# A change to a kernel

A Trainium2 kernel in Tile for eight cores. Each change is traced through the code before it is run; then its result is given, and at the end why.

## The inputs

From the reference program:

~~~python
D_MODEL = 1024
BATCH = 1
SEQ = 512
DEPTH = 2
D_MIX = 1024
MLA_HEADS = 8
QK_NOPE = 64
QK_ROPE = 32
QK_HEAD = QK_NOPE + QK_ROPE
V_HEAD = 64
Q_LORA = 384
KV_LORA = 256
MLA_WIDTH = MLA_HEADS * V_HEAD
ROPE_THETA = 10000.0
Q_BLOCK = 128
POOL_WINDOWS = (2, 4, 8, 16)
POOL_GROUPS = len(POOL_WINDOWS)
POOL_WIDTH = D_MIX - MLA_WIDTH
POOL_GROUP_DIM = POOL_WIDTH // POOL_GROUPS
D_IN = Q_LORA + KV_LORA + QK_ROPE + POOL_WIDTH
D_FF = 2816
EPS = 1e-6
kernel_name = "hybrid_mla_pool_macaron_encoder"
_drawn_inputs = setup_float32
def setup_float32(seed: int = 0) -> dict:
    key = jax.random.key(0)
    ks = jax.random.split(key, 20)
    f32 = jnp.float32
    def w(k, shape, fan_in):
        return jax.random.normal(k, shape, f32) * (fan_in ** -0.5)
    def gain(k, shape):
        return 1.0 + 0.02 * jax.random.normal(k, shape, f32)
    return {
        "x": jax.random.normal(ks[0], (BATCH, SEQ, D_MODEL), f32),
        "ffn1_norm": gain(ks[1], (DEPTH, D_MODEL)),
        "ffn1_w_gu": w(ks[2], (DEPTH, D_MODEL, 2 * D_FF), D_MODEL),
        "ffn1_w_down": w(ks[3], (DEPTH, D_FF, D_MODEL), D_FF),
        "mix_norm": gain(ks[4], (DEPTH, D_MODEL)),
        "w_in": w(ks[5], (DEPTH, D_MODEL, D_IN), D_MODEL),
        "q_lat_norm": gain(ks[6], (DEPTH, Q_LORA)),
        "kv_lat_norm": gain(ks[7], (DEPTH, KV_LORA)),
        "w_uq": w(ks[8], (DEPTH, Q_LORA, MLA_HEADS * QK_HEAD), Q_LORA),
        "w_uk": w(ks[9], (DEPTH, KV_LORA, MLA_HEADS * QK_NOPE), KV_LORA),
        "w_uv": w(ks[10], (DEPTH, KV_LORA, MLA_HEADS * V_HEAD), KV_LORA),
        "q_norm": gain(ks[11], (DEPTH, QK_HEAD)),
        "k_norm": gain(ks[12], (DEPTH, QK_HEAD)),
        "w_pool": w(ks[13], (DEPTH, POOL_GROUPS, POOL_GROUP_DIM, POOL_GROUP_DIM), POOL_GROUP_DIM),
        "pool_scale": gain(ks[14], (DEPTH, POOL_WIDTH)),
        "w_out": w(ks[15], (DEPTH, D_MIX, D_MODEL), D_MIX),
        "ffn2_norm": gain(ks[16], (DEPTH, D_MODEL)),
        "ffn2_w_gu": w(ks[17], (DEPTH, D_MODEL, 2 * D_FF), D_MODEL),
        "ffn2_w_down": w(ks[18], (DEPTH, D_FF, D_MODEL), D_FF),
    }
def setup_float32(seed=0):
    import zlib
    import numpy as np
    out = dict(_drawn_inputs(seed))
    spreads = {}
    factors = {'ffn1_norm': 4.879,
     'mix_norm': 3.926,
     'q_lat_norm': 8.0,
     'kv_lat_norm': 8.0,
     'q_norm': 8.0,
     'k_norm': 8.0,
     'pool_scale': 4.023,
     'ffn2_norm': 6.246}
    for name, (base, spread) in spreads.items():
        noise = np.random.default_rng([zlib.crc32(name.encode()), seed]).standard_normal(out[name].shape)
        drawn = base * np.exp(spread * noise) if base else spread * noise
        out[name] = __import__('jax').numpy.asarray(drawn.astype(out[name].dtype))
    for name, factor in factors.items():
        out[name] = (out[name] * factor).astype(out[name].dtype)
    return out
def setup_inputs():
    return {k: jnp.asarray(v).astype(jnp.bfloat16) for k, v in setup_float32(0).items()}
~~~

## The kernel

This version passes the check below. Parts that the changes do not touch are left out, as marked.

~~~python
import numpy as np
import ml_dtypes
import concourse.bass as bass
from concourse import mybir
ALL = ("core_a", "core_b", "hbm")
BF = mybir.dt.bfloat16
F32 = mybir.dt.float32
F16 = mybir.dt.float16
I32 = mybir.dt.int32
ACT = mybir.ActivationFunctionType
ALU = mybir.AluOpType
AX = mybir.AxisListType
GROUPS = [list(range(8))]
EPS = 1e-6
HID = 352
LAT = {"P": 0.2, "V": 0.13, "S": 0.2, "G": 0.1}
def input_shard_spec():
    return {
        "ffn1_w_down": (None, ALL, None),
        "ffn2_w_down": (None, ALL, None),
        "w_uq": (None, None, ALL),
        "w_uk": (None, None, ALL),
        "w_uv": (None, None, ALL),
        "w_pool": (None, ("core_a", "core_b"), None, "hbm"),
        "pool_scale": (None, ALL),
    }
def _rope_table():
    pos = np.arange(512, dtype=np.float32)
    inv = (10000.0 ** (-np.arange(0, 32, 2, dtype=np.float32) / 32)).astype(np.float32)
    ang = pos[:, None] * inv[None, :]
    c, s = np.cos(ang), np.sin(ang)
    tab = np.concatenate([c, c, -s, s], axis=1).astype(np.float32)
    return np.ascontiguousarray(tab.reshape(4, 128, 64).transpose(1, 0, 2))
def _band_table():
    out = np.zeros((8, 128, 5, 128), np.float32)
    for core in range(8):
# ... lines 37 to 39 left out
        for i in range(512):
            lo, hi = max(i - left, 0), min(i + right + 1, 512)
            full[lo:hi, i] = 1.0 / (hi - lo)
            full[i, i] -= 1.0
        blk = lambda a, b: full[a * 128 : a * 128 + 128, b * 128 : b * 128 + 128]
# ... lines 45 to 47 left out
    def __init__(self):
        self.t = None
class Sched:
    def __init__(self):
        self.free = {"P": 0.0, "V": 0.0, "S": 0.0, "G": 0.0}
        self.threads = []
        self.n = 0
    def spawn(self, gen, t, prio=0):
        ev = Ev()
        self.n += 1
        self._next({"gen": gen, "prio": prio, "n": self.n, "ev": ev}, t, None)
        return ev
    def _next(self, th, t, eng):
        self.now = t + LAT.get(eng, 0.0)
        try:
            th["req"] = th["gen"].send(eng)
        except StopIteration:
            th["ev"].t = self.now
            return
        if isinstance(th["req"], tuple):
            th["req"], th["sp"] = {th["req"][0]: th["req"][1]}, th["req"][2] if len(th["req"]) > 2 else 0
        else:
            th["sp"] = 0
        same = eng == "P" and isinstance(th["req"], dict) and "P" in th["req"]
        th["t"] = t if same else self.now
        self.threads.append(th)
    def run(self):
        while self.threads:
            best = None
            for th in self.threads:
                r = th["req"]
                if isinstance(r, Ev):
                    if r.t is None:
                        continue
                    key = (max(th["t"], r.t), -1, 0, th["n"])
                    eng = None
                elif isinstance(r, float):
                    key, eng = (th["t"] + r, -1, 0, th["n"]), None
                else:
                    eng = min(r, key=lambda e: max(th["t"], self.free[e]) + r[e])
                    key = (max(th["t"], self.free[eng]), th["sp"], th["prio"], th["n"])
                if best is None or key < best[0]:
                    best = (key, th, eng)
            key, th, eng = best
            self.threads.remove(th)
            if eng is None:
                self._next(th, key[0], None)
            else:
                end = key[0] + th["req"][eng]
                self.free[eng] = end
                self._next(th, end, eng)
def kernel(tc, ins, outs):
    nc = tc.nc
    v, s, pe, sp = nc.vector, nc.scalar, nc.tensor, nc.sync
    out = outs[0]
    ident_d = nc.inline_tensor(np.eye(128).astype(ml_dtypes.bfloat16), name="ident_tab")
    rope_d = nc.inline_tensor(_rope_table(), name="rope_tab")
    band_d = nc.inline_tensor(_band_table(), name="band_tab")
    sc = Sched()
    with (
        tc.sbuf_pool(name="const", bufs=1) as cp,
        tc.sbuf_pool(name="wts", bufs=1) as wp,
        tc.sbuf_pool(name="act", bufs=2) as ap,
        tc.sbuf_pool(name="st", bufs=2) as stp,
        tc.psum_pool(name="ps", bufs=1) as pp,
    ):
        def bank(tag, dtype=F32, shape=None):
            return pp.tile(shape or [128, 512], dtype, tag=tag, bufs=1, name="bk" + tag)
        ident = cp.tile([128, 128], BF, name="ident")
        s.dma_start(out=ident[:], in_=ident_d[:, :])
        xrow = [ap.tile([128, 1024], BF, tag=f"fin{j}", bufs=1, name=f"xrow{j}") for j in range(4)]
        sp.dma_start(out=xrow[0][:], in_=ins["x"][0, 0:128, :])
        gsrc = cp.tile([48, 128], BF, name="gsrc")
        for n, key in enumerate(("ffn1_norm", "mix_norm", "ffn2_norm")):
# ... lines 122 to 125 left out
        x0 = cp.tile([128, 4, 128], BF, name="x0")
        id16 = cp.tile([128, 128], F16, name="id16")
        id8 = cp.tile([128, 128], F16, name="id8")
        sel = cp.tile([128, 64], F16, name="sel")
        ones = cp.tile([128, 128], BF, name="ones")
        lones = cp.tile([128, 2], BF, name="lones")
        warm = cp.tile([128, 128], BF, name="warm")
        epsc = cp.tile([128, 2], F32, name="epsc")
        gains = cp.tile([128, 3, 2, 8], F32, name="gains")
        wgu = [wp.tile([128, 8, 2, 384], BF, name=f"wgu{i}") for i in range(3)]
        wdn = [wp.tile([128, 3, 1024], BF, name=f"wdn{i}") for i in range(3)]
# ... lines 137 to 151 left out
        def dn_dmas(f):
            l, key = f // 2, ("ffn1", "ffn2")[f % 2]
            dsrc = ins[key + "_w_down"][l]
            return [
                lambda t=t, k=k: sp.dma_start(out=wdn[f % 3][0:k, t, :], in_=dsrc[t * 128 : t * 128 + k, :])
                for t, k in ((0, 128), (1, 128), (2, 96))
            ]
        rope = cp.tile([128, 4, 64], F32, name="rope")
        band = cp.tile([128, 5, 128], BF, name="band")
        mixw = [{}, {}]
        def mix_dmas(l):
            m, o = mixw[l], []
            def tile(key, shape):
                m[key] = wp.tile(shape, BF, name=f"{key}_{l}")
                return m[key]
            def dma(dst, src, at=None):
                o.append((dst[0:1] if at is None else at, lambda: sp.dma_start(out=dst, in_=src)))
            wic = ins["w_in"][l].rearrange("(c p) n -> p c n", p=128)
            wlt = ins["w_in"][l][:, 0:640].rearrange("(c p) (t n) -> p c t n", p=128, n=128)
            ls = tile("ls", [128, 8, 128])
# ... lines 172 to 175 left out
            row = tile("row", [128, 8, 128])
# ... lines 177 to 198 left out
        def gate(*tiles):
            yield ("G", 0.1)
            for t in tiles:
                nc.gpsimd.memset(t, 0.0)
# ... lines 203 to 216 left out
        def loader():
            for t0, dt, groups in load_plan:
                if t0 > sc.now:
                    yield float(t0 - sc.now)
                for grp in groups:
                    if isinstance(grp, Ev):
                        yield grp
                        continue
                    yield from gate(*[g[0] for g in grp])
                    for g in grp:
                        g[1]()
                    yield float(dt)
        def pairs(items, n):
            return [items[i : i + n] for i in range(0, len(items), n)]
        gud = lambda f: [(wgu[f % 3][0:1, cc * 2, h, 0:1], d) for (cc, h), d in zip(
# ... lines 232 to 241 left out
        def prep_mix(l):
            m = mixw[l]
            E = lambda dv, ds: {"V": dv, "S": ds}
            def ev(e, dst, src, scale=None):
                if e == "S":
                    s.activation(dst, src, ACT.Copy, scale=1.0 if scale is None else scale)
                elif scale is None:
                    v.tensor_copy(dst, src)
                else:
                    v.tensor_scalar(dst, src, scale, None, ALU.mult)
            lg = wp.tile([128, 5], F32, name=f"latgf{l}")
            ev((yield E(0.07, 0.2)), lg[:], m["latg"][:])
            m["uq"] = wp.tile([128, 3, 128], F16, name=f"wuq{l}")
            m["ukv"] = wp.tile([128, 2, 128], F16, name=f"wukv{l}")
# ... lines 256 to 261 left out
            m["ps"] = wp.tile([128, 1], F32, name=f"pscale{l}")
            ev((yield E(0.07, 0.2)), m["ps"][64:128, :], m["psb"][64:128, :])
            g = wp.tile([128, 2, 96], F32, name=f"qkg{l}")
            ev((yield E(0.15, 0.2)), g[:, 0, :], m["qkb"][:, 0, :], 1.0 / 16)
            ev((yield E(0.15, 0.2)), g[:, 1, :], m["qkb"][:, 1, :], float(np.sqrt(96.0)))
            tab = wp.tile([128, 4, 256], F32, name=f"qktab{l}")
# ... lines 268 to 278 left out
        def rsqrt(val, n, o):
            y = stp.tile([128, n], I32, tag=f"rs0_{n}", bufs=4, name="rs0")
            yield ("V", 0.08)
            v.tensor_scalar(y[:], val.bitcast(I32), -0.5, float(0x5F1FFFF9), ALU.mult, ALU.add)
            y = y[:].bitcast(F32)
            for it, (k0, k1) in enumerate(((-0.703952253, 0.703952253 * 2.38924456), (-0.5, 1.5))):
                a = stp.tile([128, n], F32, tag=f"rsa_{n}", bufs=4, name="rsa")
                b = stp.tile([128, n], F32, tag=f"rsb_{n}", bufs=4, name="rsb")
                y1 = stp.tile([128, n], F32, tag=f"rsy_{n}_{it}", bufs=4, name="rsy")
                yield ("V", 0.08)
                v.tensor_tensor(a[:], y, y, ALU.mult)
                yield ("V", 0.08)
                v.scalar_tensor_tensor(b[:], a[:], k0, val, ALU.mult, ALU.mult)
                yield ("V", 0.08)
                v.scalar_tensor_tensor(y1[:], b[:], k1, y, ALU.add, ALU.mult)
                y = y1[:]
            o[0] = y
# ... lines 296 to 304 left out
        def buffer(kind, j):
            if kind in ("aa", "ao"):
                return ap.tile([128, 8, 128], F16, tag="recv", bufs=8, name="recv")
            if kind in ("xm", "xf"):
                return ap.tile([128, 8, 128], F16, tag="xa", bufs=12, name="xa")
            if kind == "la":
                return ap.tile([128, 5, 128], F16, tag=f"la{j}", bufs=1, name="la")
            return ap.tile([128, 8, 128], BF, tag=f"fin{j}", bufs=1, name="fin")
# ... lines 313 to 325 left out
        def broadcast(key, src, out, **pat):
            yield opened[key]
            yield ("G", 0.1)
            dst = cur["buf"].pop(key)
            sem = cur["sem"][key]
            inc = cur["cc"].remote_dma_broadcast_einops(dst[:], src, remote_sem=sem, **pat)
            cur["cc"].wait_inc(sem, inc, acquire=[dst[:]])
            out.append(dst)
            if not cur["buf"]:
                cur["cm"].__exit__(None, None, None)
                open_block()
        def copy(e, dst, src, **kw):
            if e == "S":
                s.activation(dst, src, ACT.Copy, **kw)
            else:
                v.tensor_copy(dst, src)
        xT, xa = {}, {}
        def norm_gather(j, kind, l):
            x = xT[j]
            sq = ap.tile([128, 8, 16], BF, tag=f"sq{j}", bufs=1, name="sq")
            yield ("S", 0.2)
            s.activation(sq[:], x[:], ACT.Square)
            xg = ap.tile([128, 8, 16], F32, tag=f"xg{j}", bufs=1, name="xg")
            g = gains[:, kind, l, :].unsqueeze(2).to_broadcast([128, 8, 16])
            def gained():
                yield gready
                yield ("V", 0.2)
                v.tensor_tensor(xg[:], x[:], g, ALU.mult)
            sc.spawn(gained(), sc.now - 0.15, -1)
            ps = bank(f"a{j}", F32, [128, 16])
            yield ("P", 0.25, -2)
            for c in range(8):
                pe.matmul(ps[:], lhsT=ones[:], rhs=sq[:, c, :], start=(c == 0), stop=(c == 7))
            val = stp.tile([128, 16], F32, tag="val", bufs=4, name="val")
            yield ("V", 0.08)
            v.tensor_scalar(val[:], ps[:], 1.0 / 1024, EPS, ALU.mult, ALU.add)
            o = [None]
            yield from rsqrt(val[:], 16, o)
            xn = ap.tile([128, 8, 16], F16, tag=f"xn{j}", bufs=2, name="xn")
            yield ("V", 0.2)
            v.tensor_tensor(xn[:], xg[:], o[0].unsqueeze(1).to_broadcast([128, 8, 16]), ALU.mult)
            o = []
            key = (("xm", l) if kind == 1 else ("xf", 2 * l + kind // 2), j)
            yield from broadcast(key, xn[:].rearrange("p c r -> p (c r)"), o, repeat="R p f -> S p R f")
            dst = o[0]
            xa[j] = lambda c: dst[:, :, c * 16 : c * 16 + 16]
            yield 1.7
        def first_norm(j):
            xr = xrow[j]
            junk = ap.tile([128, 1024], BF, tag=f"part{j}", bufs=1, name="xjunk")
            ss = stp.tile([128, 1], F32, tag="xss", bufs=4, name="xss")
            yield ("S", 1.0)
            s.activation(junk[:], xr[:], ACT.Square, accum_out=ss[:])
            val = stp.tile([128, 1], F32, tag="xval", bufs=4, name="xval")
            yield ("V", 0.08)
            v.tensor_scalar(val[:], ss[:], 1.0 / 1024, EPS, ALU.mult, ALU.add)
            o = [None]
            yield from rsqrt(val[:], 1, o)
            xs = ap.tile([128, 8, 128], F16, tag="recv", bufs=8, name="xs")
            yield ("V", 0.35)
            v.tensor_scalar(xs[:].rearrange("p c d -> p (c d)"), xr[:], o[0], None, ALU.mult)
            pt = bank(f"a{j}", F16, [128, 8, 128])
            dst = ap.tile([128, 8, 128], F16, tag="xa", bufs=12, name="xa")
            g = gains[:, 0, 0, :]
            yield gready
            evs = []
            def ev_v():
                yield ("V", 0.62)
                v.tensor_tensor(
                    dst[:, 0:4, :], pt[:, 0:4, :], g[:, 0:4].unsqueeze(2).to_broadcast([128, 4, 128]), ALU.mult
                )
            def ev_s():
                for c in range(4, 8):
                    yield ("S", 0.2)
                    s.activation(dst[:, c, :], pt[:, c, :], ACT.Copy, scale=g[:, c : c + 1])
            for hf in range(2):
                yield ("P", 0.45)
                for c in range(hf * 4, hf * 4 + 4):
                    pe.transpose(pt[:, c, :], xs[:, c, :], id16[:])
                evs.append(sc.spawn((ev_v, ev_s)[hf](), sc.now))
            for e in evs:
                yield e
            xa[j] = lambda c: dst[:, c, :]
        def load_xT(j):
            pt = bank(f"b{j}", BF, [128, 128])
            yield ("P", 0.1)
            pe.transpose(pt[:], x0[:, j, :], ident[:])
            t = ap.tile([128, 8, 16], F32, tag=f"xT{j}", bufs=2, name="xT")
            yield ("V", 0.2)
            v.tensor_copy(t[:], pt[:].rearrange("p (r c) -> p c r", c=8))
            xT[j] = t
        def evac_reduce(key, j, mm, dur, idm, pr, last=False, on_pe=True):
            part = ap.tile([128, 8, 8, 16], F16, tag=f"part{j}", bufs=1, name="part")
            evs = []
            def evac(ps, hf, eng):
                e = yield (eng or {"S": 0.48, "V": 0.6})
                src = ps[:].rearrange("p c (S r) -> p S c r", r=16)
                copy(e, part[:, :, hf * 4 : hf * 4 + 4, :], src)
            for hf in range(2):
                ps = bank(("a", "b")[hf] + str(j), F32, [128, 4, 128])
                yield ("P", dur * 4, pr)
                for c in range(4):
                    mm(ps[:, c, :], hf * 4 + c)
                evs.append(sc.spawn(evac(ps, hf, None), sc.now))
            yield evs[0]
            yield evs[1]
            o = []
            yield from broadcast((key, j), part[:].rearrange("p S c r -> p S (c r)"), o, rearrange="R p S f -> S p R f")
            recv = o[0]
            arrive = sc.now + 1.6
            if j not in xT:
                yield from load_xT(j)
            yield float(max(0.0, arrive - sc.now))
            if on_pe:
                red = bank(f"a{j}", F32, [128, 128])
                yield ("P", 0.53, -1)
                for r in range(8):
                    pe.matmul(red[:], lhsT=idm[:], rhs=recv[:, r, :], start=(r == 0), stop=(r == 7))
            else:
                red = ap.tile([128, 128], F32, tag=f"red{j}", bufs=1, name="red")
                yield ("V", 1.14)
                v.tensor_reduce(red[:], recv[:].rearrange("p R f -> p f R"), AX.X, ALU.add)
            k = 8.0 if idm is id8 and not on_pe else 1.0
            yield ("V", 0.2)
            rv = red[:].rearrange("p (c r) -> p c r", c=8)
            if last:
                xo = ap.tile([128, 16, 8], BF, tag=f"xo{j}", bufs=1, name="xo")
                v.scalar_tensor_tensor(xo[:].rearrange("p r c -> p c r"), rv, k, xT[j][:], ALU.mult, ALU.add)
                xT[j] = xo
                return
            xn = ap.tile([128, 8, 16], F32, tag=f"xT{j}", bufs=2, name="xT")
            v.scalar_tensor_tensor(xn[:], rv, k, xT[j][:], ALU.mult, ALU.add)
            xT[j] = xn
        def ffn(f, j, last=False):
            pr = 10 + 10 * f
            w, x = wgu[f % 3], xa[j]
            gp, up = bank(f"a{j}", F32, [128, 3, 128]), bank(f"b{j}", F32, [128, 3, 128])
            th = ap.tile([128, 3, 128], F32, tag="th", bufs=3, name="th")
            sg = ap.tile([128, 3, 128], F32, tag="sg", bufs=3, name="sg")
            h = ap.tile([128, 3, 128], F16, tag=f"h{j}", bufs=1, name="h")
            def silu(t0, t1):
                n = t1 - t0
                yield ("S", 0.05 + 0.105 * n)
                s.activation(th[:, t0:t1], gp[:, t0:t1], ACT.Tanh, scale=0.5)
                yield ("V", 0.06 + 0.135 * n)
                v.scalar_tensor_tensor(sg[:, t0:t1], th[:, t0:t1], 1.0, gp[:, t0:t1], ALU.add, ALU.mult)
                yield ("V", 0.06 + 0.135 * n)
                v.scalar_tensor_tensor(h[:, t0:t1], sg[:, t0:t1], 1.0 / 32, up[:, t0:t1], ALU.mult, ALU.mult)
            evs = []
            for t in range(3):
                for hh, ps in ((0, gp), (1, up)):
                    yield ("P", 0.53, pr)
                    for c in range(8):
                        pe.matmul(
                            ps[:, t, :],
                            lhsT=w[:, c, hh, t * 128 : t * 128 + 128],
                            rhs=x(c),
                            start=(c == 0),
                            stop=(c == 7),
                        )
                if t == 1:
                    evs.append(sc.spawn(silu(0, 2), sc.now))
                if t == 2:
                    evs.append(sc.spawn(silu(2, 3), sc.now))
            yield evs[0]
            yield evs[1]
            if f == 0 and j == 3:
                ffn0_done.t = sc.now
            if j == 1 and f % 2 == 0:
                pgo[f // 2].t = sc.now
            def mm(ps, c):
                for t in range(3):
                    k = 128 if t < 2 else 96
                    pe.matmul(
                        ps,
                        lhsT=wdn[f % 3][0:k, t, c * 128 : c * 128 + 128],
                        rhs=h[0:k, t, :],
                        start=(t == 0),
                        stop=(t == 2),
                    )
            yield from evac_reduce(("aa", f), j, mm, 0.2, id8, pr - 5, last)
        pgo = [Ev(), Ev()]
        mx = []
        for l in range(2):
            d = {"front": [Ev() for _ in range(4)], "prow_ev": [Ev() for _ in range(4)]}
            d["prow"] = wp.tile([128, 4, 128], F16, name=f"prow{l}")
            d["qT"] = wp.tile([128, 4, 128], F16, name=f"qT{l}")
            d["kT"] = wp.tile([128, 4, 128], F16, name=f"kT{l}")
            d["vb"] = wp.tile([128, 4, 66], F16, name=f"vb{l}")
            d["qk"] = wp.tile([128, 4, 2, 97], F16, name=f"qk{l}")
            nc.gpsimd.memset(d["kT"][96:97, :, :], -1.0)
            nc.gpsimd.memset(d["vb"][:, :, 64:65], 1.0)
            mx.append(d)
        def front(l, j):
            m, d, x = mixw[l], mx[l], xa[j]
            lsq = ap.tile([128, 5, 128], BF, tag=f"lsq{j}", bufs=1, name="lsq")
            def prow(zt):
                zr = bank(f"b{j}", F32, [128, 128])
                yield ("P", 0.07, 1)
                pe.matmul(zr[:], lhsT=zt, rhs=id16[:], start=True, stop=True)
                yield ("S", 0.16)
                s.activation(d["prow"][:, j, :], zr[:], ACT.Copy)
            def z(ps, w):
                for c in range(8):
                    pe.matmul(ps, lhsT=w[:, c, :], rhs=x(c), start=(c == 0), stop=(c == 7))
            pr = 18 + 20 * l
            zb = bank(f"b{j}", F32, [128, 2, 128])
            yield ("P", 0.53, pr - 3)
            z(zb[:, 0, :], m["ls"])
            lb = ap.tile([128, 2, 128], F16, tag=f"lb{j}", bufs=1, name="lb")
            e = yield {"S": 0.16, "V": 0.2}
            copy(e, lb[:, 0, :], zb[:, 0, :])
            o = []
            yield from broadcast(
                (("la", l), j), lb[0:80, 0, :], o, repeat="R (t j) f -> S (R j) t f", sizes={"t": 5}
            )
            la = o[0]
            arrive = sc.now + 1.7
            yield ("P", 0.53, pr)
            z(zb[:, 1, :], m["row"])
            e = yield {"S": 0.16, "V": 0.2}
            copy(e, lb[:, 1, :], zb[:, 1, :])
            kpe, zt = lb[:, 0, :], lb[:, 1, :]
            ep = sc.spawn(prow(zt), sc.now)
            yield float(max(0.0, arrive - sc.now))
            def squares():
                yield ("V", 0.4)
                v.tensor_tensor(lsq[:], la[:], la[:], ALU.mult)
            sqd = sc.spawn(squares(), sc.now)
            ph = bank(f"a{j}", F32, [128, 322])
            yield ("P", 0.45, 1)
            for t in range(3):
                pe.matmul(ph[:, 0:128], lhsT=la[:, t, :], rhs=m["uq"][:, t, :], start=(t == 0), stop=(t == 2))
            for t in range(2):
                pe.matmul(ph[:, 192:320], lhsT=la[:, 3 + t, :], rhs=m["ukv"][:, t, :], start=(t == 0), stop=(t == 1))
            pe.matmul(ph[:, 128:192], lhsT=kpe, rhs=sel[:], start=True, stop=True)
            ph_done = sc.now
            yield sqd
            yield ("P", 0.1, 1)
            for o, a, n in ((320, 0, 3), (321, 3, 2)):
                for t in range(n):
                    pe.matmul(
                        ph[:, o : o + 1],
                        lhsT=lsq[:, a + t, :],
                        rhs=lones[:, o - 320 : o - 319],
                        start=(t == 0),
                        stop=(t == n - 1),
                    )
            ss = stp.tile([128, 4], F32, tag="ss", bufs=4, name="ss")
            tq = ap.tile([128, 256], F32, tag="tq", bufs=4, name="tq")
            def sumsq(col, lo, hi):
                junk = ap.tile([128, 96], BF, tag="junk", bufs=4, name="junk")
                yield ("S", 0.25)
                s.activation(junk[:, 0 : hi - lo], ph[:, lo:hi], ACT.Square, accum_out=ss[:, col : col + 1])
            def gainrope():
                yield ("V", 0.34)
                v.tensor_tensor(tq[:], ph[:, 0:256], m["tab"][:, j, :], ALU.mult)
                pv = tq[:, 64:192].rearrange("p (a b) -> p a b", a=2)
                yield ("V", 0.1)
                v.tensor_tensor(pv[:, :, 0:32], pv[:, :, 0:32], pv[:, :, 32:64], ALU.add)
            t0 = ph_done
            eq = [sc.spawn(sumsq(*a), t0) for a in ((1, 128, 160), (2, 192, 256), (0, 0, 96))]
            val = stp.tile([128, 3], F32, tag="val3", bufs=4, name="val3")
            tt = stp.tile([128, 4], F32, tag="tt", bufs=4, name="tt")
            yield ("V", 0.08)
            v.tensor_tensor(tt[:, 0:2], ph[:, 320:322], epsc[:], ALU.add)
            yield ("V", 0.08)
            v.tensor_copy(val[:, 1:2], tt[:, 1:2])
            eg = sc.spawn(gainrope(), sc.now)
            for e in eq:
                yield e
            yield ("V", 0.08)
            v.scalar_tensor_tensor(tt[:, 2:3], ss[:, 1:2], tt[:, 1:2], ss[:, 2:3], ALU.mult, ALU.add)
            yield ("V", 0.08)
            v.scalar_tensor_tensor(val[:, 0:1], tt[:, 0:1], EPS, ss[:, 0:1], ALU.mult, ALU.add)
            yield ("V", 0.08)
            v.scalar_tensor_tensor(val[:, 2:3], tt[:, 1:2], 96.0 * EPS, tt[:, 2:3], ALU.mult, ALU.add)
            o = [None]
            yield from rsqrt(val[:], 3, o)
            r = o[0]
            qk = d["qk"]
            yield eg
            def kscale():
                yield ("V", 0.08)
                v.scalar_tensor_tensor(tt[:, 3:4], r[:, 2:3], tt[:, 1:2], r[:, 1:2], ALU.mult, ALU.mult)
                yield ("V", 0.08)
                v.tensor_scalar(qk[:, j, 1, 64:96], tq[:, 128:160], tt[:, 3:4], None, ALU.mult)
            ek = sc.spawn(kscale(), sc.now)
            def vscale():
                yield ("S", 0.2)
                s.activation(d["vb"][:, j, 0:64], ph[:, 256:320], ACT.Copy, scale=r[:, 1:2])
            def qscale():
                yield ("V", 0.1)
                v.tensor_scalar(qk[:, j, 0, 0:96], tq[:, 0:96], r[:, 0:1], None, ALU.mult)
            eqs = sc.spawn(qscale(), sc.now)
            yield ("S", 0.2)
            s.activation(qk[:, j, 1, 0:64], tq[:, 192:256], ACT.Copy, scale=r[:, 2:3])
            evv = sc.spawn(vscale(), sc.now)
            yield ek
            yield eqs
            yield ep
            pt = bank(f"b{j}", F16, [96, 2, 128])
            yield ("P", 0.14, 1)
            pe.transpose(pt[:, 1, :], qk[:, j, 1, 0:96], id16[:])
            pe.transpose(pt[:, 0, :], qk[:, j, 0, 0:96], id16[:])
            yield ("S", 0.16)
            s.activation(d["kT"][0:96, j, :], pt[:, 1, :], ACT.Copy)
            yield ("V", 0.12)
            v.tensor_copy(d["qT"][0:96, j, :], pt[:, 0, :])
            yield evv
        def attend(l, j):
            m, d = mixw[l], mx[l]
            qk, qT, kT, vb, prow = d["qk"], d["qT"], d["kT"], d["vb"], d["prow"]
            ay = ap.tile([128, 128], F16, tag=f"ay{j}", bufs=1, name="ay")
            def pool():
                pm = bank(f"b{j}", F32, [128, 128])
                terms = [(j, 0 if j == 0 else (2 if j == 3 else 1))]
                if j < 3:
                    terms.append((j + 1, 3))
                if j > 0:
                    terms.append((j - 1, 4))
                yield ("P", 0.2, 3)
                for n, (jj, b) in enumerate(terms):
                    pe.matmul(pm[:], lhsT=prow[:, jj, :], rhs=band[:, b, :], start=(n == 0), stop=(n == len(terms) - 1))
                mxd = ap.tile([128, 128], F16, tag="mxd", bufs=4, name="mxd")
                yield ("S", 0.16)
                s.activation(mxd[:], pm[:], ACT.Copy)
                py = bank(f"b{j}", F32, [128, 128])
                yield ("P", 0.07, 3)
                pe.matmul(py[64:128, :], lhsT=m["pool"][:], rhs=mxd[:], start=True, stop=True)
                yield ("S", 0.25)
                s.activation(ay[64:128, :], py[64:128, :], ACT.Copy, scale=m["ps"][64:128, :])
            pd = sc.spawn(pool(), sc.now, 3)
            ps = bank(f"a{j}", F32, [128, 512])
            yield ("P", 0.27, 2)
            pe.matmul(ps[:], lhsT=qT[0:96, j, :], rhs=kT[0:96, :, :], start=True, stop=True)
            yield ("V", 0.6)
            v.tensor_reduce(qk[:, j, 0, 96:97], ps[:], AX.X, ALU.max)
            pt = bank(f"a{j}", F16, [97, 128])
            yield ("P", 0.07, 1)
            pe.transpose(pt[:], qk[:, j, 0, :], id16[:])
            yield ("V", 0.1)
            v.tensor_copy(qT[96:97, j, :], pt[96:97, :])
            yield pd
            st = bank(f"b{j}", F32, [128, 4, 128])
            yield ("P", 0.27, 1)
            for t in range(4):
                pe.matmul(st[:, t, :], lhsT=kT[0:97, t, :], rhs=qT[0:97, j, :], start=True, stop=True)
            pT = ap.tile([128, 4, 128], F16, tag=f"pT{j}", bufs=1, name="pT")
            yield ("S", 0.48)
            s.activation(pT[:], st[:], ACT.Exp, scale=16.0)
            po = bank(f"a{j}", F32, [128, 65])
            yield ("P", 0.15, 1)
            for t in range(4):
                pe.matmul(po[:], lhsT=pT[:, t, :], rhs=vb[:, t, 0:65], start=(t == 0), stop=(t == 3))
            rc = stp.tile([128, 1], F32, tag="rc", bufs=4, name="rc")
            yield ("V", 0.07)
            v.reciprocal(rc[:], po[:, 64:65])
            av = ap.tile([128, 64], F16, tag="av", bufs=4, name="av")
            yield ("V", 0.12)
            v.tensor_scalar(av[:], po[:, 0:64], rc[:], None, ALU.mult)
            pa = bank(f"a{j}", F16, [64, 128])
            yield ("P", 0.07, 1)
            pe.transpose(pa[:], av[:], id16[:])
            yield ("V", 0.12)
            v.tensor_copy(ay[0:64, :], pa[:])
            def mm(dst, c):
                pe.matmul(dst, lhsT=m["out"][:, c * 128 : c * 128 + 128], rhs=ay[:], start=True, stop=True)
            yield from evac_reduce(("ao", l), j, mm, 0.07, id16, 4)
        gready = Ev()
        def consts():
# ... lines 697 to 700 left out
            v.memset(lones[:, 1:2], 1.0 / 256)
            v.memset(epsc[:, 0:1], 96.0 * EPS)
            v.memset(epsc[:, 1:2], EPS)
            gps = bank("b0", BF, [128, 48])
            yield ("P", 0.1)
            pe.transpose(gps[:], gsrc[:], ident[0:48, 0:48])
# ... lines 707 to 716 left out
        def chunk(j):
# ... lines 718 to 739 left out
            xr = ap.tile([128, 128], BF, tag=f"xr{j}", bufs=1, name="xr")
# ... lines 741 to 756 left out
        def keep_warm(begin, end):
            if begin is not None:
                yield begin
            ps = bank("b0", F32, [128, 128])
            while end.t is None:
                yield ("P", 0.1, 99)
                if end.t is None:
                    pe.matmul(ps[:], lhsT=warm[:], rhs=warm[:], start=True, stop=True)
        def late(gen, t):
            yield t
            yield from gen
        ET = mybir.EngineType
# ... lines 769 to 780 left out
~~~

## The check

Each version is built for the chip and then run in the instruction-level simulator with its race detector on. The run must end, and the outputs must be finite and agree with the reference within bounds. A version can fail by a data race, a semaphore race, a deadlock, NaN or inf, wrong values, a read of memory that it has not written, or a refusal by the build. The simulator fills memory that was never written with NaN and refuses most reads of bytes that still belong to an earlier tile. Tile gives a tile its slot at its first write; tiles of one tag take their slots in the order in which the code first writes them, while other ready work may be reordered; a deadlock over slots is found when the kernel is built.

## Change 1, to the kernel above

~~~diff
--- before.py
+++ after.py
@@ -52,18 +52,25 @@
         self.free = {"P": 0.0, "V": 0.0, "S": 0.0, "G": 0.0}
         self.threads = []
         self.n = 0
-    def spawn(self, gen, t, prio=0):
+        self.prio = 0
+        self.hold = None
+    def spawn(self, gen, t, prio=None):
         ev = Ev()
+        prio = self.prio if prio is None else prio
         self.n += 1
         self._next({"gen": gen, "prio": prio, "n": self.n, "ev": ev}, t, None)
         return ev
     def _next(self, th, t, eng):
         self.now = t + LAT.get(eng, 0.0)
+        caller, self.prio = self.prio, th["prio"]
+        now = self.now
         try:
             th["req"] = th["gen"].send(eng)
         except StopIteration:
-            th["ev"].t = self.now
+            th["ev"].t = now
             return
+        finally:
+            self.prio, self.now = caller, now
         if isinstance(th["req"], tuple):
             th["req"], th["sp"] = {th["req"][0]: th["req"][1]}, th["req"][2] if len(th["req"]) > 2 else 0
         else:
@@ -84,6 +91,10 @@
                 elif isinstance(r, float):
                     key, eng = (th["t"] + r, -1, 0, th["n"]), None
                 else:
+                    if self.hold not in (None, th["prio"]):
+                        r = {e: d for e, d in r.items() if e != "V"}
+                        if not r:
+                            continue
                     eng = min(r, key=lambda e: max(th["t"], self.free[e]) + r[e])
                     key = (max(th["t"], self.free[eng]), th["sp"], th["prio"], th["n"])
                 if best is None or key < best[0]:
@@ -351,7 +362,7 @@
                 yield gready
                 yield ("V", 0.2)
                 v.tensor_tensor(xg[:], x[:], g, ALU.mult)
-            sc.spawn(gained(), sc.now - 0.15, -1)
+            eg = sc.spawn(gained(), sc.now - 0.15)
             ps = bank(f"a{j}", F32, [128, 16])
             yield ("P", 0.25, -2)
             for c in range(8):
@@ -361,9 +372,12 @@
             v.tensor_scalar(val[:], ps[:], 1.0 / 1024, EPS, ALU.mult, ALU.add)
             o = [None]
             yield from rsqrt(val[:], 16, o)
+            yield eg
             xn = ap.tile([128, 8, 16], F16, tag=f"xn{j}", bufs=2, name="xn")
             yield ("V", 0.2)
             v.tensor_tensor(xn[:], xg[:], o[0].unsqueeze(1).to_broadcast([128, 8, 16]), ALU.mult)
+            if kind == 1 and j == 3:
+                sc.hold = None
             o = []
             key = (("xm", l) if kind == 1 else ("xf", 2 * l + kind // 2), j)
             yield from broadcast(key, xn[:].rearrange("p c r -> p (c r)"), o, repeat="R p f -> S p R f")
@@ -384,25 +398,25 @@
             xs = ap.tile([128, 8, 128], F16, tag="recv", bufs=8, name="xs")
             yield ("V", 0.35)
             v.tensor_scalar(xs[:].rearrange("p c d -> p (c d)"), xr[:], o[0], None, ALU.mult)
-            pt = bank(f"a{j}", F16, [128, 8, 128])
+            pta, ptb = bank(f"a{j}", F16, [128, 5, 128]), bank(f"b{j}", F16, [128, 3, 128])
             dst = ap.tile([128, 8, 128], F16, tag="xa", bufs=12, name="xa")
             g = gains[:, 0, 0, :]
             yield gready
             evs = []
             def ev_v():
-                yield ("V", 0.62)
+                yield ("V", 0.76, -1)
                 v.tensor_tensor(
-                    dst[:, 0:4, :], pt[:, 0:4, :], g[:, 0:4].unsqueeze(2).to_broadcast([128, 4, 128]), ALU.mult
+                    dst[:, 0:5, :], pta[:], g[:, 0:5].unsqueeze(2).to_broadcast([128, 5, 128]), ALU.mult
                 )
             def ev_s():
-                for c in range(4, 8):
-                    yield ("S", 0.2)
-                    s.activation(dst[:, c, :], pt[:, c, :], ACT.Copy, scale=g[:, c : c + 1])
-            for hf in range(2):
-                yield ("P", 0.45)
-                for c in range(hf * 4, hf * 4 + 4):
-                    pe.transpose(pt[:, c, :], xs[:, c, :], id16[:])
-                evs.append(sc.spawn((ev_v, ev_s)[hf](), sc.now))
+                for c in range(3):
+                    yield ("S", 0.25, -1)
+                    s.activation(dst[:, 5 + c, :], ptb[:, c, :], ACT.Copy, scale=g[:, 5 + c : 6 + c])
+            for lo, hi, ps, ev in ((0, 5, pta, ev_v), (5, 8, ptb, ev_s)):
+                yield ("P", 0.1 * (hi - lo), -1)
+                for c in range(lo, hi):
+                    pe.transpose(ps[:, c - lo, :], xs[:, c, :], id16[:])
+                evs.append(sc.spawn(ev(), sc.now))
             for e in evs:
                 yield e
             xa[j] = lambda c: dst[:, c, :]
@@ -436,6 +450,8 @@
             if j not in xT:
                 yield from load_xT(j)
             yield float(max(0.0, arrive - sc.now))
+            if j == 3 and key[0] == "aa" and key[1] in (0, 2):
+                sc.hold = sc.prio
             if on_pe:
                 red = bank(f"a{j}", F32, [128, 128])
                 yield ("P", 0.53, -1)
@@ -459,34 +475,35 @@
         def ffn(f, j, last=False):
             pr = 10 + 10 * f
             w, x = wgu[f % 3], xa[j]
-            gp, up = bank(f"a{j}", F32, [128, 3, 128]), bank(f"b{j}", F32, [128, 3, 128])
+            ba, bb = bank(f"a{j}", F32, [128, 2, 2, 128]), bank(f"b{j}", F32, [128, 2, 1, 128])
             th = ap.tile([128, 3, 128], F32, tag="th", bufs=3, name="th")
             sg = ap.tile([128, 3, 128], F32, tag="sg", bufs=3, name="sg")
             h = ap.tile([128, 3, 128], F16, tag=f"h{j}", bufs=1, name="h")
-            def silu(t0, t1):
+            def silu(t0, t1, ps):
                 n = t1 - t0
                 yield ("S", 0.05 + 0.105 * n)
-                s.activation(th[:, t0:t1], gp[:, t0:t1], ACT.Tanh, scale=0.5)
+                s.activation(th[:, t0:t1], ps[:, 0], ACT.Tanh, scale=0.5)
                 yield ("V", 0.06 + 0.135 * n)
-                v.scalar_tensor_tensor(sg[:, t0:t1], th[:, t0:t1], 1.0, gp[:, t0:t1], ALU.add, ALU.mult)
+                v.scalar_tensor_tensor(sg[:, t0:t1], th[:, t0:t1], 1.0, ps[:, 0], ALU.add, ALU.mult)
                 yield ("V", 0.06 + 0.135 * n)
-                v.scalar_tensor_tensor(h[:, t0:t1], sg[:, t0:t1], 1.0 / 32, up[:, t0:t1], ALU.mult, ALU.mult)
+                v.scalar_tensor_tensor(h[:, t0:t1], sg[:, t0:t1], 1.0 / 32, ps[:, 1], ALU.mult, ALU.mult)
             evs = []
             for t in range(3):
-                for hh, ps in ((0, gp), (1, up)):
+                for hh in range(2):
+                    ps = ba[:, hh, t, :] if t < 2 else bb[:, hh, 0, :]
                     yield ("P", 0.53, pr)
                     for c in range(8):
                         pe.matmul(
-                            ps[:, t, :],
+                            ps,
                             lhsT=w[:, c, hh, t * 128 : t * 128 + 128],
                             rhs=x(c),
                             start=(c == 0),
                             stop=(c == 7),
                         )
                 if t == 1:
-                    evs.append(sc.spawn(silu(0, 2), sc.now))
+                    evs.append(sc.spawn(silu(0, 2, ba), sc.now))
                 if t == 2:
-                    evs.append(sc.spawn(silu(2, 3), sc.now))
+                    evs.append(sc.spawn(silu(2, 3, bb), sc.now))
             yield evs[0]
             yield evs[1]
             if f == 0 and j == 3:
@@ -520,7 +537,12 @@
             m, d, x = mixw[l], mx[l], xa[j]
             lsq = ap.tile([128, 5, 128], BF, tag=f"lsq{j}", bufs=1, name="lsq")
             def prow(zt):
-                zr = bank(f"b{j}", F32, [128, 128])
+                za = bank(f"a{j}", F32, [128, 128])
+                yield ("P", 0.53, pr)
+                z(za[:], m["row"])
+                e = yield {"S": 0.16, "V": 0.2}
+                copy(e, zt, za[:])
+                zr = bank(f"a{j}", F32, [128, 128])
                 yield ("P", 0.07, 1)
                 pe.matmul(zr[:], lhsT=zt, rhs=id16[:], start=True, stop=True)
                 yield ("S", 0.16)
@@ -529,22 +551,18 @@
                 for c in range(8):
                     pe.matmul(ps, lhsT=w[:, c, :], rhs=x(c), start=(c == 0), stop=(c == 7))
             pr = 18 + 20 * l
-            zb = bank(f"b{j}", F32, [128, 2, 128])
+            zb = bank(f"b{j}", F32, [128, 128])
             yield ("P", 0.53, pr - 3)
-            z(zb[:, 0, :], m["ls"])
+            z(zb[:], m["ls"])
             lb = ap.tile([128, 2, 128], F16, tag=f"lb{j}", bufs=1, name="lb")
             e = yield {"S": 0.16, "V": 0.2}
-            copy(e, lb[:, 0, :], zb[:, 0, :])
+            copy(e, lb[:, 0, :], zb[:])
             o = []
             yield from broadcast(
                 (("la", l), j), lb[0:80, 0, :], o, repeat="R (t j) f -> S (R j) t f", sizes={"t": 5}
             )
             la = o[0]
             arrive = sc.now + 1.7
-            yield ("P", 0.53, pr)
-            z(zb[:, 1, :], m["row"])
-            e = yield {"S": 0.16, "V": 0.2}
-            copy(e, lb[:, 1, :], zb[:, 1, :])
             kpe, zt = lb[:, 0, :], lb[:, 1, :]
             ep = sc.spawn(prow(zt), sc.now)
             yield float(max(0.0, arrive - sc.now))
@@ -552,14 +570,13 @@
                 yield ("V", 0.4)
                 v.tensor_tensor(lsq[:], la[:], la[:], ALU.mult)
             sqd = sc.spawn(squares(), sc.now)
-            ph = bank(f"a{j}", F32, [128, 322])
+            ph = bank(f"b{j}", F32, [128, 322])
             yield ("P", 0.45, 1)
             for t in range(3):
                 pe.matmul(ph[:, 0:128], lhsT=la[:, t, :], rhs=m["uq"][:, t, :], start=(t == 0), stop=(t == 2))
             for t in range(2):
                 pe.matmul(ph[:, 192:320], lhsT=la[:, 3 + t, :], rhs=m["ukv"][:, t, :], start=(t == 0), stop=(t == 1))
             pe.matmul(ph[:, 128:192], lhsT=kpe, rhs=sel[:], start=True, stop=True)
-            ph_done = sc.now
             yield sqd
             yield ("P", 0.1, 1)
             for o, a, n in ((320, 0, 3), (321, 3, 2)):
@@ -571,24 +588,27 @@
                         start=(t == 0),
                         stop=(t == n - 1),
                     )
+            kv = ap.tile([128, 322], F32, tag="kv", bufs=4, name="kv")
+            yield ("S", 0.33, -1)
+            s.activation(kv[:], ph[:], ACT.Copy)
             ss = stp.tile([128, 4], F32, tag="ss", bufs=4, name="ss")
             tq = ap.tile([128, 256], F32, tag="tq", bufs=4, name="tq")
             def sumsq(col, lo, hi):
                 junk = ap.tile([128, 96], BF, tag="junk", bufs=4, name="junk")
                 yield ("S", 0.25)
-                s.activation(junk[:, 0 : hi - lo], ph[:, lo:hi], ACT.Square, accum_out=ss[:, col : col + 1])
+                s.activation(junk[:, 0 : hi - lo], kv[:, lo:hi], ACT.Square, accum_out=ss[:, col : col + 1])
             def gainrope():
                 yield ("V", 0.34)
-                v.tensor_tensor(tq[:], ph[:, 0:256], m["tab"][:, j, :], ALU.mult)
+                v.tensor_tensor(tq[:], kv[:, 0:256], m["tab"][:, j, :], ALU.mult)
                 pv = tq[:, 64:192].rearrange("p (a b) -> p a b", a=2)
                 yield ("V", 0.1)
                 v.tensor_tensor(pv[:, :, 0:32], pv[:, :, 0:32], pv[:, :, 32:64], ALU.add)
-            t0 = ph_done
+            t0 = sc.now
             eq = [sc.spawn(sumsq(*a), t0) for a in ((1, 128, 160), (2, 192, 256), (0, 0, 96))]
             val = stp.tile([128, 3], F32, tag="val3", bufs=4, name="val3")
             tt = stp.tile([128, 4], F32, tag="tt", bufs=4, name="tt")
             yield ("V", 0.08)
-            v.tensor_tensor(tt[:, 0:2], ph[:, 320:322], epsc[:], ALU.add)
+            v.tensor_tensor(tt[:, 0:2], kv[:, 320:322], epsc[:], ALU.add)
             yield ("V", 0.08)
             v.tensor_copy(val[:, 1:2], tt[:, 1:2])
             eg = sc.spawn(gainrope(), sc.now)
@@ -613,7 +633,7 @@
             ek = sc.spawn(kscale(), sc.now)
             def vscale():
                 yield ("S", 0.2)
-                s.activation(d["vb"][:, j, 0:64], ph[:, 256:320], ACT.Copy, scale=r[:, 1:2])
+                s.activation(d["vb"][:, j, 0:64], kv[:, 256:320], ACT.Copy, scale=r[:, 1:2])
             def qscale():
                 yield ("V", 0.1)
                 v.tensor_scalar(qk[:, j, 0, 0:96], tq[:, 0:96], r[:, 0:1], None, ALU.mult)
@@ -624,15 +644,18 @@
             yield ek
             yield eqs
             yield ep
-            pt = bank(f"b{j}", F16, [96, 2, 128])
+            ptk, ptq = bank(f"a{j}", F16, [96, 128]), bank(f"b{j}", F16, [96, 128])
             yield ("P", 0.14, 1)
-            pe.transpose(pt[:, 1, :], qk[:, j, 1, 0:96], id16[:])
-            pe.transpose(pt[:, 0, :], qk[:, j, 0, 0:96], id16[:])
-            yield ("S", 0.16)
-            s.activation(d["kT"][0:96, j, :], pt[:, 1, :], ACT.Copy)
+            pe.transpose(ptk[:], qk[:, j, 1, 0:96], id16[:])
+            pe.transpose(ptq[:], qk[:, j, 0, 0:96], id16[:])
+            def kT():
+                yield ("S", 0.16)
+                s.activation(d["kT"][0:96, j, :], ptk[:], ACT.Copy)
+            ekt = sc.spawn(kT(), sc.now)
             yield ("V", 0.12)
-            v.tensor_copy(d["qT"][0:96, j, :], pt[:, 0, :])
+            v.tensor_copy(d["qT"][0:96, j, :], ptq[:])
             yield evv
+            yield ekt
         def attend(l, j):
             m, d = mixw[l], mx[l]
             qk, qT, kT, vb, prow = d["qk"], d["qT"], d["kT"], d["vb"], d["prow"]
@@ -655,7 +678,7 @@
                 pe.matmul(py[64:128, :], lhsT=m["pool"][:], rhs=mxd[:], start=True, stop=True)
                 yield ("S", 0.25)
                 s.activation(ay[64:128, :], py[64:128, :], ACT.Copy, scale=m["ps"][64:128, :])
-            pd = sc.spawn(pool(), sc.now, 3)
+            pd = sc.spawn(pool(), sc.now)
             ps = bank(f"a{j}", F32, [128, 512])
             yield ("P", 0.27, 2)
             pe.matmul(ps[:], lhsT=qT[0:96, j, :], rhs=kT[0:96, :, :], start=True, stop=True)
~~~

### Trace

1. The diff, hunk by hunk.
   - `Sched` gains `self.prio` and `self.hold`. `spawn` inherits a priority, `_next` restores `prio` and `now`, and `run` strips "V" from threads whose priority is not the held one.
   - `norm_gather`: `gained` loses its -1 and its event is kept in `eg` and awaited. The hold is cleared for `kind == 1 and j == 3`.
   - `first_norm`: `pt` on a{j} becomes `pta` (a{j}, 5 blocks) and `ptb` (b{j}, 3 blocks).
   - `evac_reduce`: the hold is set for j=3, "aa", f in (0, 2).
   - `ffn`: `gp`/`up` become `ba` (t=0,1, both halves, a{j}) and `bb` (t=2, b{j}).
   - `front`: the row projection moves into `prow` on a{j}, `zb` shrinks, and `ph` goes to b{j}. A new SBUF tile `kv`, tag "kv" bufs 4, feeds the later readers. `pt` splits into `ptk` (a{j}) and `ptq` (b{j}), with a `kT` thread.
   - `attend`: `pool` inherits its priority.

2. Scheduler bookkeeping. Does `finally` corrupt the time? In `_next`, `now = self.now` is taken before `send`. A nested spawn leaves `self.now` at its own start time, much as before, and the outer `finally` restores the outer value. `th["t"]` then uses the restored time. The `except` branch sets `th["ev"].t = now` and returns through `finally`. This Python time decides trace order and, through `min(r, ...)` in `run`, the engine of a request that names two. `spawn` reads `self.prio` while the caller runs, so children inherit the caller's value. Sound.

3. The hold. Could `run` reach `best = None` and fail to unpack? It is set after `yield float(max(0.0, arrive - sc.now))` in chain 3, to `sc.prio`, that chain's own priority. From there the chain asks for P (0.53) and V (0.2, own priority), which ends `evac_reduce`. `norm_gather(3, 1, l)` follows with S, P, V 0.08, seven V steps in `rsqrt`, `yield eg`, V 0.2, and then `sc.hold = None`.
   - `eg` belongs to `gained`, now spawned without the explicit -1, so it carries the held priority and may take V. With -1 kept it would have been blocked.
   - `gready` was already awaited by `first_norm`.
   - `yield opened[key]` comes in `broadcast`, after the release; the preceding "aa" broadcast is before the hold.
   - Other threads asking for `{"S","V"}` keep S, and `th["req"][eng]` is still valid. Threads asking for V alone are skipped, not lost.

   The driver that joins `ffn` to `norm_gather` is left out. A join in one thread, or in children that inherit, closes this; the diff does not touch it.

4. `first_norm`. `pta` is 5 × 128 × 2 = 1280 bytes and `ptb` 768, each within a 2048-byte bank. The loop (0, 5) writes `pta[:, 0..4]` and (5, 8) writes `ptb[:, 0..2]` through `c - lo`. `ev_v` writes `dst[:, 0:5]`; `ev_s` writes `dst[:, 5 + c]` with gain column `5 + c`, c = 0, 1, 2, so all eight blocks are filled. Each fp16 run is 128 elements from an aligned start, so transposed pairs land properly by the Trainium skill's "PSUM — Partial Sum Buffer". The engines now read different banks.

5. Bank b0 is also used by `gps` and by `keep_warm`. Can `ptb` of j=0 deadlock there? `gps` feeds the gains, and the `ptb` transposes follow `yield gready`; the gains do not depend on `ptb`. Each `keep_warm` matmul reads only `warm` and writes `ps`, which no instruction reads. `keep_warm` takes its tile only after its `begin` event, and in this kernel that comes after `attend` of j=0, long after these `ptb` transposes, so `ptb` does not await that tile's release. There is no edge back, so no cycle.

6. `ffn` layout. `ba` is 2·2·128·4 = 2048 bytes, exactly one bank; `bb` is 1024. t=0: `ba[:, 0, 0]`, `ba[:, 1, 0]`; t=1: `ba[:, 0, 1]`, `ba[:, 1, 1]`; t=2: `bb[:, 0, 0]`, `bb[:, 1, 0]`. `silu(0, 2, ba)` reads `ps[:, 0]` of shape [128,2,128], matching `th[:, 0:2]`; `silu(2, 3, bb)` sees [128,1,128]. Each group of eight finishes before the next `start`, so a cleared bit never loses a pending sum. Gate and up are hh=0 and 1, as read. Each vector instruction has only one PSUM input. `yield evs[0]` and `yield evs[1]` precede the evacuation tiles on a{j} and b{j}.

7. `front`, banks. On b{j}: `zb` is written and copied to `lb[:, 0, :]`, then `ph`. On a{j}: `za` (row projection), its copy into `zt`, then `zr`, copied to `d["prow"][:, j, :]`. Does `prow` see its names? `z` and `pr` are closure names bound before the spawn, and `zt` is the argument `lb[:, 1, :]`. The writer `copy(e, zt, za[:])` precedes the matmul that reads `zt`. The main thread takes no a{j} tile until `ptk`, after `yield ep`. Thus the a-order is za, zr, ptk, and the b-order is zb, ph, ptq. No later tile feeds an earlier one's reader.

8. Is `kv` fully defined? `ph` receives 0:128, 192:320, 128:192, 320 and 321, all 322 columns, before `s.activation(kv[:], ph[:], ACT.Copy)`. In Tile that read follows all the writes. `ph` is 1288 bytes. Readers are `sumsq`, `gainrope`, the `epsc` add, and `vscale` through 256:320. All are SBUF reads starting at partition 0, and the copy is fp32, so values are unchanged. `t0 = sc.now` replaces `ph_done`; both are schedule times only.

   With bufs=4 and several chains, can a `kv` wait close a ring? Its last reader is `vscale`, which needs `r` from the same chain, and `kv` has already released `ph`. Four chains hold four slots; the next layer takes a slot after older readers that do not depend on it.

9. `kT` and `qT`. `ptk` and `ptq` are [96,128] fp16, 256 bytes each. The `kT` thread copies `ptk` and `yield ekt` ends the front, so the trace places it before `attend` if that awaits the front. `qk[:, j, 1, 0:96]` is written by the scalar copy (0:64) and by `kscale` (64:96); `qk[:, j, 0, 0:96]` by `qscale`. `ek` and `eqs` are awaited. The `kT` activation writes partitions 0:96, separate from the -1 row at 96.

10. `norm_gather` and `pool`. The wait on `eg` places the `xg` write before the multiply in trace order. In `attend`, `pool` owns b{j} (pm, py) while the main thread owns a{j}; `yield pd` precedes `st` on b{j}. A changed priority does not alter that.

11. Space. `kv` adds 4 × 1288 = 5152 bytes, 5248 if each slot is rounded to 32.
    - Printed act tags (without `red`, as `on_pe` stays True): fin 8192, part 8192, recv 16384, xa 24576, la 5120, sq/xg/xn/xT/xo 10240, th and sg 9216, h 3072, lsq 5120, lb 2048, tq 4096, junk 768, ay, mxd, av 2560, pT 4096, xr 1024, together 104704.
    - `wgu` and `wdn` are 55296, `mx` about 10370, const about 5250, st about 3600.
    - The mixer weights are partly unseen, roughly 28000 for two layers.

    That is about 207 KB before and 212.5 KB after, against 212992 for 208 KiB. `mix_dmas`, `prep_mix` and `chunk` are partly left out, so the total cannot be formed; this stays a real risk and not a finding.

12. Weighing. No printed line yields a cycle, an unwritten read or a wrong index. The riskiest new access is the set of readers of `kv`, closed by `s.activation(kv[:], ph[:], ACT.Copy)` over all 322 written columns. The riskiest control change is the hold, closed by `sc.hold = None` on the same chain. What remains is SBUF space, then the unseen driver. The forecast is a pass.

Verdict before the run: it passes the check (chance of passing: 75 in 100).

### Result

The version passed the check.

## Why change 1 passed

A near version read memory that it had not written, or went out of bounds:

~~~text
concourse.bass_interp.WorkerFailure: Worker process crashed during simulation: 1 (exit code 1), 2 (exit code 1), 3 (exit code 1), 5 (exit code 1), 6 (exit code 1), 7 (exit code 1), 8 (exit code 1)
Worker 1 raised RuntimeError: Attempt to read data for sbuf tensor xg_1060 (id: 193) accessed memory that's uninitialized
(The other workers' errors are in this exception's `raised`, and on stderr.)
~~~

From that version to this one:

~~~diff
--- before.py
+++ after.py
@@ -363,5 +363,5 @@
                 yield ("V", 0.2)
                 v.tensor_tensor(xg[:], x[:], g, ALU.mult)
-            sc.spawn(gained(), sc.now - 0.15, -1)
+            eg = sc.spawn(gained(), sc.now - 0.15)
             ps = bank(f"a{j}", F32, [128, 16])
             yield ("P", 0.25, -2)
@@ -373,4 +373,5 @@
             o = [None]
             yield from rsqrt(val[:], 16, o)
+            yield eg
             xn = ap.tile([128, 8, 16], F16, tag=f"xn{j}", bufs=2, name="xn")
             yield ("V", 0.2)
@@ -678,5 +679,5 @@
                 yield ("S", 0.25)
                 s.activation(ay[64:128, :], py[64:128, :], ACT.Copy, scale=m["ps"][64:128, :])
-            pd = sc.spawn(pool(), sc.now, 3)
+            pd = sc.spawn(pool(), sc.now)
             ps = bank(f"a{j}", F32, [128, 512])
             yield ("P", 0.27, 2)
~~~

The new hold could most easily have broken `norm_gather`. `evac_reduce` sets `sc.hold = sc.prio` for j=3, after "aa" with f 0 or 2. While it stands, `run` drops "V" from every request whose thread has another priority, and a V-only thread is skipped.

`gained` asks only for `("V", 0.2)` and is the sole writer of `xg`. In the near version it was spawned with -1 and nothing awaited it. The held chain could then trace the multiply that reads `xg[:]` before `gained` had traced its write. Tile orders what the code has already traced, so the read came first, and the run stopped with "sbuf tensor xg_1060 ... memory that's uninitialized". The message names the tile, not the chain; chain 3 under the hold is the likely one.

In this version `sc.spawn(gained(), sc.now - 0.15)` takes the caller's priority, so the hold lets it have V. `yield eg` puts the read after the write in the trace whatever the modelled times say. `-1` with `yield eg` would have stalled while `sc.hold = None` stands behind the multiply (not run).

The kernel before the change also spawned with -1 and awaited nothing. With no hold there, priority -1 and the long `rsqrt` chain put `gained` first.

The deciding rule, that a read must be traced after its write, is shown by the code and the message.

On a chip. No chip run of this version is shown, and a pass in the simulator leaves that open.

The trace in hindsight. The forecast was right. Step 3 decided it: `gained` carries the held priority, and "With -1 kept it would have been blocked" names half of the near fault. Step 10 gives the other half, that `eg` puts the `xg` write before the multiply. Neither says that without the wait the result is an unwritten read.

Step 9 counts "256 bytes each" for `ptk` and `ptq`: 128 fp16 per partition, correct. The `kv` count, 4 × 1288 = 5152, also holds.

Step 11 rested on a guess for the mixer weights ("roughly 28000") and could not form the total. The pass settles that space suffices, and that the left-out driver of step 3 keeps chain 3 within the held priority.

To carry over. When a change to a trace-time scheduler can hold threads back, check each spawned writer that can be held while another thread goes on to read its tile: the write must still be traced before the read, which awaiting its event gives, and the writer must still be allowed the engine while that wait stands.
